# A change to a kernel

A Trainium2 kernel in Tile for eight cores. Each change is traced through the code before it is run; then its result is given, and at the end why.

## The inputs

From the reference program:

~~~python
D_MODEL = 1024
BATCH = 1
SEQ = 1024
DEPTH = 1
HEAD_DIM = 64
SB_HEADS = 8
DIFF_HEADS = 4
SB_WIDTH = SB_HEADS * HEAD_DIM
DIFF_QK_WIDTH = DIFF_HEADS * 2 * HEAD_DIM
DIFF_V_WIDTH = DIFF_HEADS * 2 * HEAD_DIM
N_BRANCHES = 2
IN_WIDTH = 3 * SB_WIDTH + 2 * DIFF_QK_WIDTH + DIFF_V_WIDTH + N_BRANCHES * D_MODEL
D_FF = 4 * D_MODEL
BLOCK_Q = 128
ROPE_THETA = 10000.0
LN_EPS = 1e-5
RMS_EPS = 1e-5
DEEPNORM_ALPHA = (2.0 * DEPTH) ** 0.25
DEEPNORM_BETA = (8.0 * DEPTH) ** -0.25
kernel_name = "hybrid_stickbreak_diffattn_gated_deepnorm"
_drawn_inputs = setup_float32
def setup_float32(seed: int = 0) -> dict:
    key = jax.random.key(0)
    ks = jax.random.split(key, 17)
    f32 = jnp.float32
    def dense(k, shape, fan_in, gain=1.0):
        return jax.random.normal(k, shape, f32) * (fan_in ** -0.5) * gain
    x = jax.random.normal(ks[0], (BATCH, SEQ, D_MODEL), f32)
    w_in = dense(ks[1], (DEPTH, D_MODEL, IN_WIDTH), D_MODEL)
    col_gain = np.ones((IN_WIDTH,), np.float32)
    col_gain[2 * SB_WIDTH:3 * SB_WIDTH] = DEEPNORM_BETA
    v_b_start = 3 * SB_WIDTH + 2 * DIFF_QK_WIDTH
    col_gain[v_b_start:v_b_start + DIFF_V_WIDTH] = DEEPNORM_BETA
    w_in = w_in * jnp.asarray(col_gain)
    w_branch_a = dense(ks[2], (DEPTH, SB_WIDTH, D_MODEL), SB_WIDTH, DEEPNORM_BETA)
    w_branch_b = dense(ks[3], (DEPTH, DIFF_V_WIDTH, D_MODEL), DIFF_V_WIDTH, DEEPNORM_BETA)
    w_out = dense(ks[4], (DEPTH, D_MODEL, D_MODEL), D_MODEL, DEEPNORM_BETA)
    lambda_q1 = 0.1 * jax.random.normal(ks[5], (DEPTH, HEAD_DIM), f32)
    lambda_k1 = 0.1 * jax.random.normal(ks[6], (DEPTH, HEAD_DIM), f32)
    lambda_q2 = 0.1 * jax.random.normal(ks[7], (DEPTH, HEAD_DIM), f32)
    lambda_k2 = 0.1 * jax.random.normal(ks[8], (DEPTH, HEAD_DIM), f32)
    subln_gain = 1.0 + 0.02 * jax.random.normal(ks[9], (DEPTH, 2 * HEAD_DIM), f32)
    ln1_gain = 1.0 + 0.02 * jax.random.normal(ks[10], (DEPTH, D_MODEL), f32)
    ln1_bias = 0.02 * jax.random.normal(ks[11], (DEPTH, D_MODEL), f32)
    w_ff1 = dense(ks[12], (DEPTH, D_MODEL, D_FF), D_MODEL, DEEPNORM_BETA)
    w_ff2 = dense(ks[13], (DEPTH, D_FF, D_MODEL), D_FF, DEEPNORM_BETA)
    ln2_gain = 1.0 + 0.02 * jax.random.normal(ks[14], (DEPTH, D_MODEL), f32)
    ln2_bias = 0.02 * jax.random.normal(ks[15], (DEPTH, D_MODEL), f32)
    return {"x": x, "w_in": w_in, "w_branch_a": w_branch_a, "w_branch_b": w_branch_b, "w_out": w_out,
            "lambda_q1": lambda_q1, "lambda_k1": lambda_k1, "lambda_q2": lambda_q2, "lambda_k2": lambda_k2,
            "subln_gain": subln_gain, "ln1_gain": ln1_gain, "ln1_bias": ln1_bias,
            "w_ff1": w_ff1, "w_ff2": w_ff2, "ln2_gain": ln2_gain, "ln2_bias": ln2_bias}
def setup_float32(seed=0):
    import zlib
    import numpy as np
    out = dict(_drawn_inputs(seed))
    spreads = {}
    factors = {'lambda_q1': 200.0,
     'lambda_k1': 5.066,
     'lambda_q2': 7.383,
     'lambda_k2': 8.0,
     'subln_gain': 27.045,
     'ln1_gain': 8.082,
     'ln1_bias': 7.798,
     'ln2_gain': 23.935,
     'ln2_bias': 23.699,
     'w_branch_a': 2.901}
    for name, (base, spread) in spreads.items():
        noise = np.random.default_rng([zlib.crc32(name.encode()), seed]).standard_normal(out[name].shape)
        drawn = base * np.exp(spread * noise) if base else spread * noise
        out[name] = __import__('jax').numpy.asarray(drawn.astype(out[name].dtype))
    for name, factor in factors.items():
        out[name] = (out[name] * factor).astype(out[name].dtype)
    return out
def setup_inputs():
    return {k: jnp.asarray(v).astype(jnp.bfloat16) for k, v in setup_float32(0).items()}
~~~

## The kernel

This version passes the check below.

~~~python
import math
import numpy as np
import ml_dtypes
from concourse import bass, mybir
from concourse.libnrt import CoreAddress, get_dma_mask_from_physical
from concourse.replica_groups import logical_to_physical_core_id
_ALL = ("core_a", "core_b", "hbm")
BF = mybir.dt.bfloat16
F32 = mybir.dt.float32
ACT = mybir.ActivationFunctionType
ALU = mybir.AluOpType
AX = mybir.AxisListType
ALPHA = 2.0 ** 0.25
EPS = 1e-5
LAM_INIT = 0.8 - 0.6 * math.exp(0.0)
NEG = -1.0e30
def input_shard_spec():
    return {}
def _route(arm, rank):
    phys = logical_to_physical_core_id(arm.logical - arm.logical % 8 + rank, arm.node_id_4)
    to = CoreAddress.from_physical(phys)
    return to.pnc, to.rid, get_dma_mask_from_physical(arm.pa.phys, phys)
def _arrivals(arm, ranks):
    first = arm.logical - arm.logical % 8
    masks = [get_dma_mask_from_physical(logical_to_physical_core_id(first + rank, arm.node_id_4), arm.pa.phys) for rank in ranks]
    return sum(bin(mask).count("1") for mask in masks)
def _consts():
    i = np.arange(128)
    ident = np.eye(128)
    k, q = i[:, None], i[None, :]
    m_incl = np.where(k <= q, 0.0, NEG)
    ntri = np.where(k >= q, -1.0, 0.0)
    nstr = np.where(k < q, -1.0, 0.0)
    perm = np.zeros((128, 128))
    for h in (0, 64):
        for m in range(32):
            perm[h + m + 32, h + m] = -1.0
            perm[h + m, h + m + 32] = 1.0
    mats = np.stack([ident, m_incl, ntri, nstr, perm], axis=1)
    inv = 10000.0 ** (-np.arange(0, 64, 2, dtype=np.float32) / np.float32(64))
    ang = np.arange(1024, dtype=np.float32)[None, :] * inv.astype(np.float32)[:, None]
    cos, sin = np.cos(ang), np.sin(ang)
    cs = np.stack([np.concatenate([cos, cos, cos, cos]), np.concatenate([sin, sin, sin, sin])], axis=1)
    cs[:64] *= 0.125
    return mats.astype(ml_dtypes.bfloat16), cs.astype(ml_dtypes.bfloat16)
class Tri:
    def __init__(self, tile):
        self.tile = tile
    def __getitem__(self, key):
        _, b, q = key
        at = 1024 * b - 64 * b * (b - 1) - 128 * b
        return self.tile[:, at + q.start:at + q.stop]
def kernel(tc, ins, outs):
    nc = tc.nc
    out = outs[0]
    groups = [list(range(8))]
    mats_np, cs_np = _consts()
    mats_d = nc.inline_tensor(mats_np, name="own_mats")
    cs_d = nc.inline_tensor(cs_np, name="own_cossin")
    x_d = ins["x"][0]
    win_d = ins["w_in"][0]
    pid_s = nc.sync.partition_id()
    pid_a = nc.scalar.partition_id()
    sync_dep = mybir.DependencyInfo(mybir.DependencyClass.Sync, mybir.DependencyReason.DATA)
    def kp(ap):
        return ap.rearrange("(t p) c -> p t c", p=128)
    bulk = []
    later = []
    def load(out, in_, after=None):
        d = nc.sync.dma_start(out=out, in_=in_)
        if after is not None:
            tc.add_manual_dep(d.ins, after.ins.name, sync_dep, reason="exchange first")
        if len(bulk) >= 3:
            tc.add_manual_dep(d.ins, bulk[-3].ins.name, sync_dep, reason="pace")
        bulk.append(d)
    def issue(n, after=None):
        for dst, src in later[:n]:
            load(dst, src, after)
            after = None
        del later[:n]
    with (
        tc.sbuf_pool(name="pers", bufs=1) as pers,
        tc.sbuf_pool(name="share", bufs=1) as share,
        tc.sbuf_pool(name="late", bufs=1) as late,
        tc.psum_pool(name="ps", bufs=1) as ps,
        tc.manual_schedule(engines={mybir.EngineType.PE, mybir.EngineType.Activation, mybir.EngineType.DVE, mybir.EngineType.SP, mybir.EngineType.Pool}),
    ):
        mats = pers.tile([128, 5, 128], BF, name="mats")
        ident = mats[:, 0, :]
        xrow = pers.tile([128, 1024], BF, name="xrow")
        wbra = share.tile([128, 4, 1024], BF, name="wbra", offset=0)
        wbrb = share.tile([128, 4, 1024], BF, name="wbrb", offset=8192)
        wout = share.tile([128, 8, 1024], BF, name="wout", offset=16384)
        wff1 = pers.tile([128, 8, 4096], BF, name="wff1")
        wff2a = pers.tile([128, 4, 1024], BF, name="wff2a")
        lnp = pers.tile([128, 4, 1024], BF, name="lnp")
        lncol = pers.tile([128, 2, 8], BF, name="lncol")
        lncol_f = pers.tile([128, 2, 8], F32, name="lncol_f")
        sublg = pers.tile([128, 1], BF, name="sublg")
        sublg_f = pers.tile([128, 1], F32, name="sublg_f")
        lam4 = pers.tile([128, 4, 64], BF, name="lam4")
        lamt = pers.tile([128, 8], F32, name="lamt")
        lamp = pers.tile([128, 2, 64], F32, name="lamp")
        mhalf = pers.tile([128, 4], F32, name="mhalf")
        nc.gpsimd.memset(mhalf[:], -0.5)
        epst = pers.tile([128, 1], F32, name="epst")
        nc.gpsimd.memset(epst[:], EPS)
        g_send = [pers.tile([128, 8, 128], BF, name=f"g_send{g}") for g in range(2)]
        g_recv = [pers.tile([128, 8, 128], BF, name=f"g_recv{g}") for g in range(2)]
        ya_send = pers.tile([128, 8, 64], BF, name="ya_send")
        ya_recv = pers.tile([128, 8, 64], BF, name="ya_recv")
        yd_send = pers.tile([128, 8, 128], BF, name="yd_send")
        yd_recv = pers.tile([128, 8, 128], BF, name="yd_recv")
        vd_recv = pers.tile([128, 8, 64], BF, name="vd_recv")
        xT = late.tile([128, 8, 1024], BF, name="xT", offset=0)
        wG = late.tile([128, 8, 256], BF, name="wG", offset=16384)
        coll_cm = tc.collective(replica_groups=groups, shared_outs=[g_recv[0][:], g_recv[1][:], yd_recv[:], ya_recv[:], vd_recv[:]], sems=5)
        coll = coll_cm.__enter__()
        def a2a(n, dst, src):
            inc = coll.remote_dma_broadcast_einops(dst[:], src[:], remote_sem=coll.sems[n], rearrange="R p S f -> S p R f")
            coll.wait_inc(coll.sems[n], inc, acquire=[dst[:]])
            return coll.last_trigger
        def mm(shape=(128, 512), dtype=F32):
            return ps.tile(list(shape), dtype, name="mm", tag="mm", bufs=6)
        def keep_warm(n, src=None):
            src = xrow[:, 0:512] if src is None else src
            spare = mm()
            for _ in range(n):
                nc.tensor.matmul(spare[:], src[:, 0:128], src, start=True, stop=True)
        with tc.sbuf_pool(name="ph1", bufs=1) as p1:
            wA = p1.tile([128, 8, 256], BF, name="wA")
            wV = p1.tile([128, 8, 128], BF, name="wV")
            vd_send = p1.tile([128, 8, 64], BF, name="vd_send")
            sq2 = p1.tile([128, 1024], BF, name="sq2")
            skA = p1.tile([128, 1024], BF, name="skA")
            kz = p1.tile([128, 1024], BF, name="kz")
            dq = p1.tile([128, 1024], BF, name="dq")
            dk = p1.tile([128, 1024], BF, name="dk")
            vv = p1.tile([128, 8, 193], BF, name="vv")
            cs = p1.tile([128, 2, 1024], BF, name="cs")
            draw = p1.tile([128, 1024], BF, name="draw")
            dt1 = p1.tile([128, 512], BF, name="dt1")
            dt2 = p1.tile([128, 512], BF, name="dt2")
            m2 = p1.tile([128, 2, 8], F32, name="m2")
            negmb = p1.tile([128, 8], BF, name="negmb")
            rl = p1.tile([128, 8], F32, name="rl")
            st = p1.tile([128, 16], F32, name="st")
            px_cm = tc.sbuf_pool(name="px", bufs=1)
            px = px_cm.__enter__()
            x_sb = px.tile([128, 8, 1024], BF, name="x_sb")
            nc.vector.memset(dt1[:], 0.0)
            keep_warm(6, dt1[:])
            nc.vector.memset(kz[64:128, :], 0.0)
            nc.gpsimd.memset(dq[64:128, :], 0.0)
            nc.gpsimd.memset(dk[64:128, :], 0.0)
            nc.gpsimd.memset(dk[64:65, :], 1.0)
            nc.vector.memset(vv[:, :, 192:193], 1.0)
            def wcol(pid, base, w):
                return kp(win_d[:, bass.ds(pid * w + base, w)])
            def xload(i):
                nc.sync.dma_start(out=x_sb[:, i, :], in_=x_d[i * 128:(i + 1) * 128, :])
            nc.scalar.dma_start(out=mats[:, 0:1, :], in_=mats_d[:, 0:1, :])
            nc.scalar.activation(out=rl[:, 0:1], in_=mhalf[:, 0:1], func=ACT.Softplus)
            for i in range(4):
                xload(i)
            nc.sync.dma_start(out=wA[:, :, 0:64], in_=wcol(pid_s, 0, 64))
            nc.sync.dma_start(out=wA[:, :, 64:128], in_=wcol(pid_s, 512, 64))
            xload(4)
            nc.sync.dma_start(out=wA[:, :, 128:192], in_=wcol(pid_s, 1536, 64))
            nc.sync.dma_start(out=wA[:, :, 192:256], in_=wcol(pid_s, 2048, 64))
            for i in range(5, 8):
                xload(i)
            nc.sync.dma_start(out=mats[:, 1:5, :], in_=mats_d[:, 1:5, :])
            nc.sync.dma_start(out=cs[:], in_=cs_d[:])
            nc.sync.dma_start(out=wV[:, :, 0:64], in_=wcol(pid_s, 1024, 64))
            nc.sync.dma_start(out=wV[:, :, 64:128], in_=wcol(pid_s, 2560, 64))
            nc.sync.dma_start(out=wG[:], in_=wcol(pid_s, 3072, 256))
            for n, nm in enumerate(("lambda_q1", "lambda_k1", "lambda_q2", "lambda_k2")):
                nc.sync.dma_start(out=lam4[:, n, :], in_=ins[nm][0:1, :].broadcast_to([128, 64]))
            nc.sync.dma_start(out=sublg[:], in_=ins["subln_gain"].rearrange("o d -> d o"))
            nc.sync.dma_start(out=lncol[:, 0, :], in_=ins["ln1_gain"][0].rearrange("(t p) -> p t", p=128))
            nc.sync.dma_start(out=lncol[:, 1, :], in_=ins["ln1_bias"][0].rearrange("(t p) -> p t", p=128))
            nc.sync.dma_start(out=xrow[:], in_=x_d[bass.ds(pid_s * 128, 128), :])
            wb, wa, wo, w1, w2 = (kp(ins[nm][0]) for nm in ("w_branch_b", "w_branch_a", "w_out", "w_ff1", "w_ff2"))
            for dst, src in ((wbrb, wb), (wbra, wa)):
                for c in range(2):
                    later.append((dst[:, 2 * c:2 * c + 2, :], src[:, 2 * c:2 * c + 2, :]))
            for c in range(4):
                later.append((wout[:, 2 * c:2 * c + 2, :], wo[:, 2 * c:2 * c + 2, :]))
            for c in range(16):
                later.append((wff1[:, :, c * 256:(c + 1) * 256], w1[:, :, c * 256:(c + 1) * 256]))
            for n, nm in enumerate(("ln1_gain", "ln1_bias", "ln2_gain", "ln2_bias")):
                later.append((lnp[:, n, :], ins[nm][0:1, :].broadcast_to([128, 1024])))
            for c in range(2):
                later.append((wff2a[:, 2 * c:2 * c + 2, :], w2[:, 2 * c:2 * c + 2, :]))
            issue(17)
            def xpose(i):
                tp = mm((128, 8, 128), BF)
                for t in range(8):
                    nc.tensor.transpose(tp[:, t, :], x_sb[:, i, t * 128:(t + 1) * 128], ident)
                cols = slice(i * 128, (i + 1) * 128)
                if i == 4:
                    nc.scalar.copy(out=xT[:, :, cols], in_=tp[:])
                elif i == 7:
                    nc.scalar.copy(out=xT[:, 0:4, cols], in_=tp[:, 0:4, :])
                    nc.vector.tensor_copy(out=xT[:, 4:8, cols], in_=tp[:, 4:8, :])
                else:
                    nc.vector.tensor_copy(out=xT[:, :, cols], in_=tp[:])
            def proj_s(h):
                hs = slice(h * 512, (h + 1) * 512)
                pa = mm()
                for t in range(8):
                    nc.tensor.matmul(pa[:], wA[:, t, 0:128], xT[:, t, hs], start=t == 0, stop=t == 7)
                nc.scalar.activation(out=sq2[0:64, hs], in_=pa[0:64, :], func=ACT.Copy, scale=0.125)
                nc.vector.tensor_copy(out=kz[0:64, hs], in_=pa[64:128, :])
                nc.vector.tensor_copy(out=sq2[64:128, hs], in_=sq2[0:64, hs])
            def key_steps(h):
                lo, hi = max(128, 512 * h), 512 * (h + 1)
                nc.vector.tensor_copy(out=skA[0:64, hi - 512:hi], in_=kz[0:64, hi - 512:hi])
                nc.vector.tensor_scalar(out=skA[64:128, lo - 128:hi - 128], in0=kz[0:64, lo:hi], scalar1=-1.0, scalar2=None, op0=ALU.mult)
            def proj_d(h):
                hs = slice(h * 512, (h + 1) * 512)
                pd = mm()
                for t in range(8):
                    nc.tensor.matmul(pd[:], wA[:, t, 128:256], xT[:, t, hs], start=t == 0, stop=t == 7)
                nc.scalar.copy(out=draw[:, hs], in_=pd[:])
            def rope(h):
                hs = slice(h * 512, (h + 1) * 512)
                pr = mm()
                nc.tensor.matmul(pr[:], mats[:, 4, :], draw[:, hs], start=True, stop=True)
                (nc.gpsimd if h == 0 else nc.vector).tensor_tensor(out=dt1[:], in0=draw[:, hs], in1=cs[:, 0, hs], op=ALU.mult)
                nc.vector.tensor_tensor(out=dt2[:], in0=pr[:], in1=cs[:, 1, hs], op=ALU.mult)
                nc.vector.tensor_tensor(out=dq[0:64, hs], in0=dt1[0:64, :], in1=dt2[0:64, :], op=ALU.add)
                nc.vector.tensor_tensor(out=dk[0:64, hs], in0=dt1[64:128, :], in1=dt2[64:128, :], op=ALU.add)
            def cols(b, h):
                return max(128 * b, 512 * h), 512 * (h + 1)
            def keep(block, op):
                nc.gpsimd.affine_select(out=block, in_=block, pattern=[[1, 128]], compare_op=op, fill=0.0, base=0, channel_multiplier=-1)
            def pass_a(b, h):
                lo, hi = cols(b, h)
                n = hi - lo
                z = mm()
                nc.tensor.matmul(z[:, 0:n], kz[:, 128 * b:128 * b + 128], sq2[:, lo:hi], start=True, stop=True)
                nc.scalar.activation(out=sp[:, b, lo:hi], in_=z[:, 0:n], func=ACT.Softplus)
                if lo == 128 * b:
                    keep(sp[:, b, lo:lo + 128], ALU.is_gt)
            def pass_1(i, c):
                n = min(512, 128 * (i + 1) - 512 * c)
                last = 512 * c + n == 128 * (i + 1)
                zz = mm()
                nc.tensor.matmul(zz[:, 0:n], dq[:, i * 128:(i + 1) * 128], dk[:, 512 * c:512 * c + n], start=True, stop=not last)
                if last:
                    nc.tensor.matmul(zz[:, n - 128:n], mats[:, 1, :], ident, start=False, stop=True)
                nc.vector.tensor_reduce(out=m2[:, c, i:i + 1], in_=zz[:, 0:n], axis=AX.X, op=ALU.max, negate=True)
            def rowmax_a(h):
                fs = slice(4 * h, 4 * h + 4)
                if h == 0:
                    nc.vector.tensor_copy(out=negmb[:, fs], in_=m2[:, 0, fs])
                else:
                    nc.vector.tensor_tensor(out=negmb[:, fs], in0=m2[:, 0, fs], in1=m2[:, 1, fs], op=ALU.min)
            def rowmax_b(h):
                mr = mm()
                for i in range(4):
                    nc.tensor.matmul(mr[64:65, i * 128:(i + 1) * 128], negmb[:, 4 * h + i:4 * h + i + 1], ident, start=True, stop=True, tile_position=(0, 64))
                nc.vector.tensor_copy(out=dq[64:65, h * 512:(h + 1) * 512], in_=mr[64:65, :])
            def values(i):
                pv = mm()
                for t in range(8):
                    nc.tensor.matmul(pv[:, 0:128], xT[:, t, i * 128:(i + 1) * 128], wV[:, t, :], start=t == 0, stop=t == 7)
                nc.vector.tensor_copy(out=vv[:, i, 0:128], in_=pv[:, 0:128])
            def trade_values():
                nc.vector.tensor_copy(out=vd_send[:], in_=vv[:, :, 64:128])
                got = set()
                for arm in tc.SwitchCoreId([mybir.EngineType.Pool]):
                    peer = arm.logical % 8 ^ 1
                    pnc, rid, mask = _route(arm, peer)
                    coll.remote_dma(vd_recv[:], vd_send[:], remote_sem=coll.sems[4], pid=pnc, routing_id=rid, dma_engine_mask=mask)
                    got.add(_arrivals(arm, [peer]))
                (inc,) = got
                coll.wait_inc(coll.sems[4], inc, acquire=[vd_recv[:]])
            P = [ps.tile([128, 512], F32, name=f"P{h}", tag=f"acc{h}", bufs=1) for h in range(2)]
            def chain(b, h):
                lo, hi = cols(b, h)
                base = 512 * h
                diag = lo == 128 * b
                first = diag and hi - lo == 128
                if not first:
                    plo, _ = cols(b + 1, h)
                    nc.tensor.matmul(P[h][:, plo - base:512], mats[:, 3, :], sp[:, b + 1, plo:hi], start=False, stop=False, skip_group_check=True)
                    nc.tensor.matmul(P[h][:, plo - base:512], skA[:, 128 * b:128 * b + 128], sq2[:, plo:hi], start=False, stop=True, skip_group_check=True)
                if diag:
                    nc.tensor.matmul(P[h][:, lo - base:lo - base + 128], kz[:, 128 * b:128 * b + 128], sq2[:, lo:lo + 128], start=first, stop=False, skip_group_check=True)
                nc.tensor.matmul(P[h][:, lo - base:512], mats[:, 2, :], sp[:, b, lo:hi], start=False, stop=True, skip_group_check=True)
                nc.scalar.activation(out=aT[:, b, lo:hi], in_=P[h][:, lo - base:512], func=ACT.Exp)
                if diag:
                    keep(aT[:, b, lo:lo + 128], ALU.is_gt)
            def pass_2(b, h):
                lo, hi = cols(b, h)
                n = hi - lo
                z = mm()
                nc.tensor.matmul(z[:, 0:n], dk[:, 128 * b:128 * b + 128], dq[:, lo:hi], start=True, stop=True)
                nc.scalar.activation(out=pT[:, b, lo:hi], in_=z[:, 0:n], func=ACT.Exp)
                if lo == 128 * b:
                    keep(pT[:, b, lo:lo + 128], ALU.is_ge)
            def av_d(i):
                po = mm()
                for b in range(i + 1):
                    nc.tensor.matmul(po[:, 0:129], pT[:, b, i * 128:(i + 1) * 128], vv[:, b, 64:193], start=b == 0, stop=b == i)
                nc.vector.reciprocal(out=rl[:, i:i + 1], in_=po[:, 128:129])
                return nc.vector.tensor_scalar(out=yd_send[:, i, :], in0=po[:, 0:128], scalar1=rl[:, i:i + 1], scalar2=None, op0=ALU.mult)
            def av_s(h):
                po = mm((128, 4, 64))
                for j in range(4):
                    i = 4 * h + j
                    for b in range(i + 1):
                        nc.tensor.matmul(po[:, j, :], aT[:, b, i * 128:(i + 1) * 128], vv[:, b, 0:64], start=b == 0, stop=b == i)
                nc.scalar.copy(out=ya_send[:, 4 * h:4 * h + 4, :], in_=po[:])
            def gate_pieces(g, h, k):
                hs = slice(h * 512, (h + 1) * 512)
                held = {}
                def piece(t0):
                    if t0 == 0:
                        held["p"] = mm()
                    pg = held["p"]
                    for t in range(t0, t0 + k):
                        nc.tensor.matmul(pg[:], wG[:, t, g * 128:(g + 1) * 128], xT[:, t, hs], start=t == 0, stop=t == 7)
                    if t0 + k == 8:
                        gt = p1.tile([128, 512], F32, name="gt", tag="draw")
                        nc.scalar.activation(out=gt[:], in_=pg[:], func=ACT.Tanh, scale=0.5)
                        return nc.vector.tensor_scalar(out=g_send[g][:, 4 * h:4 * h + 4, :], in0=gt[:].rearrange("p (s f) -> p s f", s=4), scalar1=0.5, scalar2=0.5, op0=ALU.mult, op1=ALU.add)
                return [lambda t0=t0: piece(t0) for t0 in range(0, 8, k)]
            for i in range(4):
                xpose(i)
            proj_s(0)
            xpose(4)
            proj_d(0)
            for i in range(5, 8):
                xpose(i)
            px_cm.__exit__(None, None, None)
            p1b_cm = tc.sbuf_pool(name="p1b", bufs=1, reuse_waits="tile")
            p1b = p1b_cm.__enter__()
            sp, aT, pT = (Tri(p1b.tile([128, 4608], BF, name=nm)) for nm in ("sp", "aT", "pT"))
            for b in (3, 2, 1, 0):
                pass_a(b, 0)
            rope(0)
            proj_s(1)
            proj_d(1)
            key_steps(0)
            pass_a(7, 1)
            pass_a(6, 1)
            pass_a(5, 1)
            pass_1(0, 0)
            pass_a(4, 1)
            rope(1)
            pass_1(1, 0)
            pass_a(3, 1)
            key_steps(1)
            values(0)
            pass_1(2, 0)
            pass_a(2, 1)
            pass_1(3, 0)
            rowmax_a(0)
            pass_a(1, 1)
            values(1)
            pass_a(0, 1)
            pass_1(4, 0)
            pass_1(4, 1)
            values(2)
            rowmax_b(0)
            chain(7, 1)
            values(3)
            pass_1(5, 0)
            chain(6, 1)
            chain(3, 0)
            values(4)
            pass_1(5, 1)
            chain(5, 1)
            chain(2, 0)
            values(5)
            pass_2(0, 0)
            pass_1(6, 0)
            chain(4, 1)
            values(6)
            pass_1(6, 1)
            pass_2(1, 0)
            chain(1, 0)
            pass_1(7, 0)
            chain(3, 1)
            values(7)
            pass_1(7, 1)
            trade_values()
            chain(0, 0)
            pass_2(2, 0)
            gp = gate_pieces(0, 0, 2) + gate_pieces(0, 1, 2)
            chain(2, 1)
            rowmax_a(1)
            nc.vector.tensor_tensor(out=lamp[:], in0=lam4[:, 0:4:2, :], in1=lam4[:, 1:4:2, :], op=ALU.mult)
            nc.vector.tensor_reduce(out=lamt[:, 0:2], in_=lamp[:], axis=AX.X, op=ALU.add)
            nc.vector.tensor_copy(out=sublg_f[:], in_=sublg[:])
            nc.vector.tensor_copy(out=lncol_f[:], in_=lncol[:])
            pass_2(3, 0)
            gp[0]()
            nc.gpsimd.tensor_scalar(out=xrow[:], in0=xrow[:], scalar1=ALPHA, scalar2=None, op0=ALU.mult)
            rowmax_b(1)
            chain(1, 1)
            nc.scalar.activation(out=lamt[:, 2:4], in_=lamt[:, 0:2], func=ACT.Exp)
            av_s(0)
            pass_2(0, 1)
            pass_2(1, 1)
            chain(0, 1)
            nc.vector.tensor_tensor(out=lamt[:, 4:5], in0=lamt[:, 2:3], in1=lamt[:, 3:4], op=ALU.subtract)
            nc.vector.tensor_scalar(out=lamt[:, 5:6], in0=lamt[:, 4:5], scalar1=LAM_INIT, scalar2=-1.0, op0=ALU.add, op1=ALU.mult)
            nlam = lamt[:, 5:6]
            pass_2(2, 1)
            gp[1]()
            pass_2(3, 1)
            nc.vector.tensor_copy(out=vv[:, :, 128:192], in_=vd_recv[:])
            av_d(0)
            av_d(1)
            pass_2(4, 1)
            gp[2]()
            av_s(1)
            a2a(3, ya_recv, ya_send)
            pass_2(5, 1)
            pass_2(6, 1)
            pass_2(7, 1)
            av_d(2)
            av_d(3)
            gp[3]()
            for i in range(4, 8):
                last = av_d(i)
            a2a(2, yd_recv, yd_send)
            issue(3, last)
            for f in gp[4:]:
                f()
            a2a(0, g_recv[0], g_send[0])
            yy = p1.tile([128, 2, 4, 128], F32, name="yy", tag="cs")
            y, ysq = yy[:, 0], yy[:, 1]
            yn = p1.tile([128, 4, 128], BF, name="yn", tag="dt1")
            ybT = p1.tile([128, 4, 128], BF, name="ybT", tag="dt2")
            yaT = p1.tile([128, 8, 128], BF, name="yaT", tag="sq2")
            for c in (0, 64):
                nc.vector.scalar_tensor_tensor(out=y[:, :, c:c + 64], in0=yd_recv[:, 1:8:2, 64 - c:128 - c], scalar=nlam, in1=yd_recv[:, 0:8:2, c:c + 64], op0=ALU.mult, op1=ALU.add)
            nc.vector.tensor_tensor(out=ysq, in0=y, in1=y, op=ALU.mult)
            nc.vector.tensor_reduce(out=st[:, 0:4], in_=ysq, axis=AX.X, op=ALU.add)
            nc.vector.tensor_scalar(out=st[:, 4:8], in0=st[:, 0:4], scalar1=1.0 / 128, scalar2=EPS, op0=ALU.mult, op1=ALU.add)
            nc.gpsimd.tensor_tensor(out=st[:, 8:12], in0=st[:, 4:8], in1=mhalf[:], op=ALU.pow)
            gate_pieces(1, 0, 8)[0]()
            tpa = mm((128, 8, 128), BF)
            yar = ya_recv[:].rearrange("p r f -> p (r f)")
            for hh in range(4):
                nc.tensor.transpose(tpa[:, hh, :], yar[:, hh * 128:(hh + 1) * 128], ident)
            nc.scalar.copy(out=yaT[:, 0:4, :], in_=tpa[:, 0:4, :])
            for hh in range(4):
                nc.vector.tensor_scalar(out=yn[:, hh, :], in0=y[:, hh, :], scalar1=st[:, 8 + hh:9 + hh], scalar2=None, op0=ALU.mult)
            last = gate_pieces(1, 1, 8)[0]()
            a2a(1, g_recv[1], g_send[1])
            issue(len(later), last)
            p1b_cm.__exit__(None, None, None)
            def yb_turn():
                tpb = mm((128, 8, 128), BF)
                for hh in range(4):
                    nc.tensor.transpose(tpb[:, hh, :], yn[:, hh, :], ident)
                nc.vector.tensor_scalar(out=ybT[:], in0=tpb[:, 0:4, :], scalar1=sublg_f[:, 0:1], scalar2=1.0 - LAM_INIT, op0=ALU.mult, op1=ALU.mult)
            mT = late.tile([128, 8, 128], BF, name="mT", offset=16384)
            pAB = {}
            for nm, w, yT in (("A", wbra, yaT), ("B", wbrb, ybT)):
                for dd in range(2):
                    if (nm, dd) == ("A", 1):
                        yb_turn()
                    pp = mm((128, 4, 128))
                    pAB[nm, dd] = pp
                    for j in range(4):
                        dcol = slice((2 * j + dd) * 128, (2 * j + dd + 1) * 128)
                        for e in range(4):
                            nc.tensor.matmul(pp[:, j, :], w[:, e, dcol], yT[:, e, :], start=e == 0, stop=e == 3)
            def row_banks():
                halves = [ps.tile([128, 512], F32, name=f"rows{n}", tag=f"acc{n}", bufs=1) for n in range(2)]
                return [(halves[0], 0, 512), (halves[1][:, 0:256], 512, 256), (mm((128, 256)), 768, 256)]
            pm = row_banks()
            for pp, lo, n in pm:
                nc.tensor.matmul(pp[:, 0:n], ident, xrow[:, lo:lo + n], start=True, stop=False)
            tA = [late.tile([128, 4, 128], BF, name=f"tA{dd}", offset=12288 + 2048 * dd) for dd in range(2)]
            tB = [late.tile([128, 4, 128], BF, name=f"tB{dd}", offset=13312 + 2048 * dd) for dd in range(2)]
            for dd in range(2):
                nc.vector.tensor_tensor(out=tA[dd][:], in0=pAB["A", dd][:], in1=g_recv[dd][:, 0:4, :], op=ALU.mult)
            for dd in range(2):
                nc.vector.tensor_tensor(out=tB[dd][:], in0=pAB["B", dd][:], in1=g_recv[dd][:, 4:8, :], op=ALU.mult)
                nc.vector.tensor_tensor(out=mT[:, 4 * dd:4 * dd + 4, :], in0=tA[dd][:], in1=tB[dd][:], op=ALU.add)
        coll_cm.__exit__(None, None, None)
        with tc.sbuf_pool(name="ph2", bufs=1, reuse_waits="tile") as p2:
            wff2b = p2.tile([128, 20, 1024], BF, name="wff2b")
            for c in range(10):
                load(wff2b[:, 2 * c:2 * c + 2, :], w2[:, 4 + 2 * c:6 + 2 * c, :])
            def rstd(mv, between=lambda: None):
                nc.scalar.activation(out=mv[:, 3:4], in_=mv[:, 1:2], func=ACT.Sqrt, bias=epst[:])
                between()
                nc.vector.reciprocal(out=mv[:, 2:3], in_=mv[:, 3:4])
                nc.vector.scalar_tensor_tensor(out=mv[:, 3:4], in0=mv[:, 0:1], scalar=-1.0, in1=mv[:, 2:3], op0=ALU.mult, op1=ALU.mult)
            def normed_back(dst, banks, mv):
                for pp, lo, n in banks[1:]:
                    nc.scalar.activation(out=dst[:, lo - 512:lo - 512 + n], in_=pp[:, 0:n], func=ACT.Identity, bias=mv[:, 3:4], scale=mv[:, 2:3])
            bs1 = p2.tile([128, 4, 6], F32, name="bs1")
            nc.scalar.activation(out=bs1[:, 0, 0:1], in_=epst[:], func=ACT.Sqrt)
            def bank_stats(bs, banks):
                for q, (k, h) in enumerate(((0, 0), (0, 256), (1, 0), (2, 0))):
                    nc.vector.bn_stats(out=bs[:, q, :], in_=banks[k][0][:, h:h + 256])
            for dd in range(2):
                for pp, lo, n in pm:
                    for j in range(4):
                        nc.tensor.matmul(pp[:, 0:n], mT[:, 4 * dd + j, :], wout[:, 2 * j + dd, lo:lo + n], start=False, stop=dd == 1 and j == 3)
            bank_stats(bs1, pm)
            keep_warm(7)
            mv1 = p2.tile([128, 4], F32, name="mv1")
            nc.vector.bn_aggr(out=mv1[:, 0:2], in_=bs1[:].rearrange("p a b -> p (a b)"))
            rstd(mv1)
            xhat = late.tile([128, 1024], BF, name="xhat", offset=18432)
            nc.vector.tensor_scalar(out=xhat[:, 0:512], in0=pm[0][0][:], scalar1=mv1[:, 0:1], scalar2=mv1[:, 2:3], op0=ALU.subtract, op1=ALU.mult)
            normed_back(xhat[:, 512:1024], pm, mv1)
            x1T = late.tile([128, 8, 128], BF, name="x1T", offset=8192)
            for ts in ((0, 1, 2, 3), (4, 5, 6), (7,)):
                tpx = mm((128, 4, 128), BF)
                for j, t in enumerate(ts):
                    nc.tensor.transpose(tpx[:, j, :], xhat[:, t * 128:(t + 1) * 128], ident)
                for j, t in enumerate(ts):
                    if t in (4, 5, 6):
                        nc.scalar.activation(out=x1T[:, t, :], in_=tpx[:, j, :], func=ACT.Identity, scale=lncol_f[:, 0, t:t + 1], bias=lncol_f[:, 1, t:t + 1])
                    else:
                        nc.vector.tensor_scalar(out=x1T[:, t, :], in0=tpx[:, j, :], scalar1=lncol_f[:, 0, t:t + 1], scalar2=lncol_f[:, 1, t:t + 1], op0=ALU.mult, op1=ALU.add)
            xa2 = late.tile([128, 1024], BF, name="xa2", offset=10240)
            wff2c = share.tile([128, 8, 1024], BF, name="wff2c", offset=16384)
            for c in range(4):
                load(wff2c[:, 2 * c:2 * c + 2, :], w2[:, 24 + 2 * c:26 + 2 * c, :])
            hT = late.tile([128, 32, 128], BF, name="hT", offset=0)
            def squared_relu(ph, f, n):
                hr = p2.tile([128, 4, 128], BF, name="hr", tag="hr", bufs=2)
                nc.scalar.activation(out=hr[:, 0:n, :], in_=ph, func=ACT.Relu)
                nc.vector.tensor_tensor(out=hT[:, f:f + n, :], in0=hr[:, 0:n, :], in1=ph, op=ALU.mult)
            first = [mm((128, 1, 128)), mm((128, 1, 128))] + [ps.tile([128, 1, 128], F32, name=f"first{n}", tag=f"acc{n}", bufs=1) for n in range(2)]
            for t in (0, 4, 1, 5, 2, 3, 6, 7):
                for f in range(4):
                    nc.tensor.matmul(first[f][:, 0, :], wff1[:, t, f * 128:(f + 1) * 128], x1T[:, t, :], start=t == 0, stop=t == 7)
            for f in range(4):
                squared_relu(first[f][:], f, 1)
            for c in range(1, 8):
                ph = mm((128, 4, 128))
                for j in range(4):
                    f = 4 * c + j
                    for t in range(8):
                        nc.tensor.matmul(ph[:, j, :], wff1[:, t, f * 128:(f + 1) * 128], x1T[:, t, :], start=t == 0, stop=t == 7)
                squared_relu(ph[:], 4 * c, 4)
                if c in (1, 2):
                    nc.scalar.activation(out=lnp[:, c - 1, :], in_=lnp[:, c - 1, :], func=ACT.Copy, scale=ALPHA)
                if c == 4:
                    nc.vector.tensor_tensor(out=xa2[:], in0=xhat[:], in1=lnp[:, 0, :], op=ALU.mult)
                if c == 5:
                    nc.vector.tensor_tensor(out=xa2[:], in0=xa2[:], in1=lnp[:, 1, :], op=ALU.add)
            bs2 = p2.tile([128, 4, 6], F32, name="bs2")
            pf = row_banks()
            for f0, f1 in ((0, 8), (8, 16), (16, 24), (24, 32)):
                for pp, lo, n in pf:
                    for f in range(f0, f1):
                        w = wff2a[:, f, lo:lo + n] if f < 4 else wff2b[:, f - 4, lo:lo + n] if f < 24 else wff2c[:, f - 24, lo:lo + n]
                        nc.tensor.matmul(pp[:, 0:n], hT[:, f, :], w, start=f == 0, stop=f == 31)
                        if f == 24:
                            nc.tensor.matmul(pp[:, 0:n], ident, xa2[:, lo:lo + n], start=False, stop=False)
            bank_stats(bs2, pf)
            mv2 = p2.tile([128, 4], F32, name="mv2")
            t0 = p2.tile([128, 512], F32, name="t0")
            xh2 = p2.tile([128, 512], BF, name="xh2")
            parts = ((0, 256), (256, 512), (512, 1024))
            o_mine = [p2.tile([128, hi - lo], BF, name=f"o_mine{lo}") for lo, hi in parts]
            nc.vector.bn_aggr(out=mv2[:, 0:2], in_=bs2[:].rearrange("p a b -> p (a b)"))
            def gained(lo, hi):
                nc.vector.scalar_tensor_tensor(out=t0[:, lo:hi], in0=pf[0][0][:, lo:hi], scalar=mv2[:, 0:1], in1=lnp[:, 2, lo:hi], op0=ALU.subtract, op1=ALU.mult)
            def scaled(k, lo, hi):
                nc.vector.scalar_tensor_tensor(out=o_mine[k][:], in0=t0[:, lo:hi], scalar=mv2[:, 2:3], in1=lnp[:, 3, lo:hi], op0=ALU.mult, op1=ALU.add)
            rstd(mv2, lambda: gained(0, 256))
            normed_back(xh2, pf, mv2)
            scaled(0, 0, 256)
            gained(256, 512)
            scaled(1, 256, 512)
            nc.vector.tensor_tensor(out=xh2[:], in0=xh2[:], in1=lnp[:, 2, 512:1024], op=ALU.mult)
            nc.vector.tensor_tensor(out=o_mine[2][:], in0=xh2[:], in1=lnp[:, 3, 512:1024], op=ALU.add)
            o_all = [share.tile([128, 8, hi - lo], BF, name=f"o_all{lo}", offset=16 * lo) for lo, hi in parts]
            sides = ((1, 2, 3), (4, 5, 6, 7))
            with tc.collective(replica_groups=groups, shared_outs=[o[:] for o in o_all], sems=6) as cc:
                for arm in tc.SwitchCoreId([mybir.EngineType.Pool]):
                    rank = arm.logical % 8
                    if rank:
                        pnc, rid, mask = _route(arm, 0)
                        for k in range(3):
                            cc.remote_dma(o_all[k][:, rank, :], o_mine[k][:], remote_sem=cc.sems[2 * k + rank // 4], pid=pnc, routing_id=rid, dma_engine_mask=mask)
                    else:
                        cc.wait_entry_barrier(synchronizes=[o[:] for o in o_all])
                        for k in range(3):
                            for side, ranks in enumerate(sides):
                                cc.wait_inc(cc.sems[2 * k + side], _arrivals(arm, ranks), acquire=[o_all[k][:, ranks[0]:ranks[-1] + 1, :]])
            with tc.If(pid_s == 0):
                for k, (lo, hi) in enumerate(parts):
                    nc.sync.dma_start(out=out[0, 0:128, lo:hi], in_=o_mine[k][:])
                for k, (lo, hi) in enumerate(parts):
                    for ranks in sides:
                        r0, r1 = ranks[0], ranks[-1] + 1
                        nc.sync.dma_start(out=out[0, 128 * r0:128 * r1, lo:hi].rearrange("(r p) f -> p r f", p=128), in_=o_all[k][:, r0:r1, :])
~~~

## The check

Each version is built for the chip and then run in the instruction-level simulator with its race detector on. The run must end, and the outputs must be finite and agree with the reference within bounds. A version can fail by a data race, a semaphore race, a deadlock, NaN or inf, wrong values, a read of memory that it has not written, or a refusal by the build. The simulator fills memory that was never written with NaN and refuses most reads of bytes that still belong to an earlier tile. Tile gives a tile its slot at its first write; tiles of one tag take their slots in the order in which the code first writes them, while other ready work may be reordered; a deadlock over slots is found when the kernel is built.

## Change 1, to the kernel above

~~~diff
--- before.py
+++ after.py
@@ -114,8 +114,6 @@
         vd_recv = pers.tile([128, 8, 64], BF, name="vd_recv")
         xT = late.tile([128, 8, 1024], BF, name="xT", offset=0)
         wG = late.tile([128, 8, 256], BF, name="wG", offset=16384)
-        coll_cm = tc.collective(replica_groups=groups, shared_outs=[g_recv[0][:], g_recv[1][:], yd_recv[:], ya_recv[:], vd_recv[:]], sems=5)
-        coll = coll_cm.__enter__()
         def a2a(n, dst, src):
             inc = coll.remote_dma_broadcast_einops(dst[:], src[:], remote_sem=coll.sems[n], rearrange="R p S f -> S p R f")
             coll.wait_inc(coll.sems[n], inc, acquire=[dst[:]])
@@ -145,9 +143,6 @@
             negmb = p1.tile([128, 8], BF, name="negmb")
             rl = p1.tile([128, 8], F32, name="rl")
             st = p1.tile([128, 16], F32, name="st")
-            px_cm = tc.sbuf_pool(name="px", bufs=1)
-            px = px_cm.__enter__()
-            x_sb = px.tile([128, 8, 1024], BF, name="x_sb")
             nc.vector.memset(dt1[:], 0.0)
             keep_warm(6, dt1[:])
             nc.vector.memset(kz[64:128, :], 0.0)
@@ -157,19 +152,18 @@
             nc.vector.memset(vv[:, :, 192:193], 1.0)
             def wcol(pid, base, w):
                 return kp(win_d[:, bass.ds(pid * w + base, w)])
-            def xload(i):
-                nc.sync.dma_start(out=x_sb[:, i, :], in_=x_d[i * 128:(i + 1) * 128, :])
+            def xload(i, n):
+                nc.sync.dma_start_transpose(out=xT[:, :, i * 128:(i + n) * 128], in_=x_d[i * 128:(i + n) * 128, :])
             nc.scalar.dma_start(out=mats[:, 0:1, :], in_=mats_d[:, 0:1, :])
             nc.scalar.activation(out=rl[:, 0:1], in_=mhalf[:, 0:1], func=ACT.Softplus)
-            for i in range(4):
-                xload(i)
-            nc.sync.dma_start(out=wA[:, :, 0:64], in_=wcol(pid_s, 0, 64))
-            nc.sync.dma_start(out=wA[:, :, 64:128], in_=wcol(pid_s, 512, 64))
-            xload(4)
-            nc.sync.dma_start(out=wA[:, :, 128:192], in_=wcol(pid_s, 1536, 64))
-            nc.sync.dma_start(out=wA[:, :, 192:256], in_=wcol(pid_s, 2048, 64))
-            for i in range(5, 8):
-                xload(i)
+            def wload(n, base):
+                nc.sync.dma_start(out=wA[:, :, 64 * n:64 * n + 64], in_=wcol(pid_s, base, 64))
+            wload(0, 0)
+            wload(1, 512)
+            xload(0, 4)
+            wload(2, 1536)
+            wload(3, 2048)
+            xload(4, 4)
             nc.sync.dma_start(out=mats[:, 1:5, :], in_=mats_d[:, 1:5, :])
             nc.sync.dma_start(out=cs[:], in_=cs_d[:])
             nc.sync.dma_start(out=wV[:, :, 0:64], in_=wcol(pid_s, 1024, 64))
@@ -194,18 +188,8 @@
             for c in range(2):
                 later.append((wff2a[:, 2 * c:2 * c + 2, :], w2[:, 2 * c:2 * c + 2, :]))
             issue(17)
-            def xpose(i):
-                tp = mm((128, 8, 128), BF)
-                for t in range(8):
-                    nc.tensor.transpose(tp[:, t, :], x_sb[:, i, t * 128:(t + 1) * 128], ident)
-                cols = slice(i * 128, (i + 1) * 128)
-                if i == 4:
-                    nc.scalar.copy(out=xT[:, :, cols], in_=tp[:])
-                elif i == 7:
-                    nc.scalar.copy(out=xT[:, 0:4, cols], in_=tp[:, 0:4, :])
-                    nc.vector.tensor_copy(out=xT[:, 4:8, cols], in_=tp[:, 4:8, :])
-                else:
-                    nc.vector.tensor_copy(out=xT[:, :, cols], in_=tp[:])
+            coll_cm = tc.collective(replica_groups=groups, shared_outs=[g_recv[0][:], g_recv[1][:], yd_recv[:], ya_recv[:], vd_recv[:]], sems=5)
+            coll = coll_cm.__enter__()
             def proj_s(h):
                 hs = slice(h * 512, (h + 1) * 512)
                 pa = mm()
@@ -329,14 +313,8 @@
                         nc.scalar.activation(out=gt[:], in_=pg[:], func=ACT.Tanh, scale=0.5)
                         return nc.vector.tensor_scalar(out=g_send[g][:, 4 * h:4 * h + 4, :], in0=gt[:].rearrange("p (s f) -> p s f", s=4), scalar1=0.5, scalar2=0.5, op0=ALU.mult, op1=ALU.add)
                 return [lambda t0=t0: piece(t0) for t0 in range(0, 8, k)]
-            for i in range(4):
-                xpose(i)
             proj_s(0)
-            xpose(4)
             proj_d(0)
-            for i in range(5, 8):
-                xpose(i)
-            px_cm.__exit__(None, None, None)
             p1b_cm = tc.sbuf_pool(name="p1b", bufs=1, reuse_waits="tile")
             p1b = p1b_cm.__enter__()
             sp, aT, pT = (Tri(p1b.tile([128, 4608], BF, name=nm)) for nm in ("sp", "aT", "pT"))
~~~

### Trace

1. The diff, hunk by hunk.
   - Hunk 1 deletes `coll_cm = tc.collective(...)` and its `__enter__` before `a2a`.
   - Hunk 2 deletes pool `px` and tile `x_sb` (16 KiB per partition).
   - Hunk 3 replaces `xload(i)` by `xload(i, n)`, a `dma_start_transpose` on SP into `xT`, called as (0, 4) and (4, 4). The `wA` loads become `wload(n, base)` and move in the order.
   - Hunk 4 deletes `xpose` and enters the collective after `issue(17)`, with the same five shared tiles and `sems=5`.
   - Hunk 5 deletes the eight `xpose` calls (eight `mm` tiles, the PSUM evacuations) and `px_cm.__exit__`.

2. Names. `a2a` and `trade_values` use `coll` as a closure variable of `kernel`. The first call that touches it is `trade_values()`, far below the new `coll = coll_cm.__enter__()`. `x_sb`, `px` and `xpose` have no remaining use in the shown code. `mats[:, 0:1, :]` is still loaded; `ident` now has its first reader in `pass_1`. That closes.

3. Shapes and bytes of the transpose. For `xload(0, 4)` the source is `x_d[0:512, :]`, [512, 1024] bf16, and the destination is `xT[:, :, 0:512]`, [128, 8, 512]. Both hold 524288 elements. `xload(4, 4)` covers rows 512 to 1023 and columns 512 to 1023. Together every byte of `xT` is written once. The old code put `x_sb[:, i, t*128:(t+1)*128]` transposed at `xT[:, t, cols]`, that is feature t*128 + p at partition p, slot t. Does the new form give the same map? A transposed source has 1024 rows folded on 128 partitions with t as the next dimension; filling by 128-row blocks gives the same (t p) order. The builder's fold is not printed, so this remains the main residual risk.

4. Legality of the transpose. The Trainium skill's DMA page asks for HWDGE, an SBUF destination, a 2-byte dtype, partitions a multiple of 16 and 32-byte alignment. SP issues it; `x` is bf16 by `setup_inputs`; `xT` has 128 partitions. `late` places `xT` at offset 0; slot t starts 2048*t bytes further and the second half adds 1024 bytes, all multiples of 32. Nothing is accumulated or cast.

5. Do two transposes corrupt each other? The skill's warning is about different descriptor streams. Both are issued from `nc.sync`, so they belong to one stream; the only ACT DMA is the plain `mats[:, 0:1, :]`. Plain DMAs beside a transpose need nothing by the same page. Their destinations in `xT` are disjoint column ranges, so no order between the two is needed.

6. Transposes against remote writes. The skill's hang page describes a hard DMA hang when a transpose is in flight with remote writes, semaphore-only ones included. With the collective entered at the old place, its ready signals would precede the transposes in program order. Now both transposes are traced first and the collective after them. Tile serializes transposes against remote-DMA sends and collective computes, so this core's later sends wait for the transposes. Can a peer's data arrive early? This collective's sends that carry data, `remote_dma` and the broadcast, read `vd_send`, `ya_send`, `yd_send` and `g_send`. Each of these is computed from this core's `xT`, and a sender needs the receivers ready through the collective's entry. No transpose appears after entry. Whether the ready signal itself is held behind an unfinished transpose is not printed; the order of the code favours it.

7. Scope of the collective. It was entered before pool `ph1` and left after it; now it is entered inside `with ... as p1` and `coll_cm.__exit__` still runs after that block ends. Is the crossed nesting harmful? The shared tiles are all in `pers`, which outlives both scopes, and the semaphores are not pool memory. `vd_send` in `p1` is released at the same point relative to the exit as before. No printed line ties the collective to the pool stack.

8. Semaphores. `sems=5`, indices 0 to 3 for `a2a` and 4 for the value trade, are unchanged, with each used once. Pool executes the entry after the `dq` and `dk` memsets rather than before; these do not touch the shared tiles. Every rank runs the same order, so no rank awaits a signal that depends on its own later work.

9. Memory of the removed pool. `p1b` formerly took the bytes that `px` had left; its three 4608-element tiles need 27648 bytes at the same stack place, and `x_sb` needed only 16384. The peak does not grow. The removed waits protected `x_sb` readers, which no longer exist. `sp`, `aT` and `pT` are written by `pass_a`, `chain` and `pass_2` before the matmuls that read them, as in unchanged lines.

10. Readers of `xT`. First trip: `proj_s(0)` reads `xT[:, t, 0:512]` for t = 0..7, all from the first transpose. Middle: `proj_s(1)` reads 512:1024 from the second. Last: the gates and `values(7)` read inside these ranges. Tile tracks each read against the DMA's write and waits for its completion. `mT`, `tA`, `hT` overlay `late` only later and after those reads, unaffected.

11. PSUM slots. Eight early `mm` tiles vanish. The long-held gate tile opens in `gp[0]` and closes in `gp[3]`; the tiles between them keep their sequence. `P[0]` and `P[1]` are in their own tags, and `chain(3, 0)` and `chain(7, 1)` still begin with `start=True` on 128 columns, clearing the bank's bits, so no earlier content of a bank matters.

12. `wload` maps 0, 1, 2, 3 to bases 0, 512, 1536, 2048 at columns 0, 64, 128, 192, the same as before.

13. Weighing. No race, slot cycle or unwritten read follows from the lines. The riskiest new access is the folded transpose into `xT[:, :, 0:512]`, closed by matching element counts, the 2-byte dtype and SP issue; next is the crossed collective scope, where the tiles in `pers` outlive both. A build refusal of the three-dimensional destination or of the scope order would be the likeliest failure, but the forecast is a pass.

Verdict before the run: it passes the check (chance of passing: 73 in 100).

### Result

The version passed the check.

## Why change 1 passed

A near version failed with a data race:

~~~text
   bass_rust.RaceCondition: Serialization hazard on a cycle of cores: each core sends the next a remote DMA, all can be in flight at once, and on each core one crossbar transpose can be in flight together with the DMA that arrives and the one it sends.
   core 0 > core 1: I-143 (complete once core 1's semaphore $255 >= 12); core 1's transpose I-182 (complete once core 1's semaphore $117 >= 16)
   core 1 > core 0: I-143 (complete once core 0's semaphore $255 >= 8); core 0's transpose I-182 (complete once core 0's semaphore $117 >= 16)
~~~

From that version to this one:

~~~diff
--- before.py
+++ after.py
@@ -115,6 +115,4 @@
         xT = late.tile([128, 8, 1024], BF, name="xT", offset=0)
         wG = late.tile([128, 8, 256], BF, name="wG", offset=16384)
-        coll_cm = tc.collective(replica_groups=groups, shared_outs=[g_recv[0][:], g_recv[1][:], yd_recv[:], ya_recv[:], vd_recv[:]], sems=5)
-        coll = coll_cm.__enter__()
         def a2a(n, dst, src):
             inc = coll.remote_dma_broadcast_einops(dst[:], src[:], remote_sem=coll.sems[n], rearrange="R p S f -> S p R f")
@@ -191,4 +189,6 @@
                 later.append((wff2a[:, 2 * c:2 * c + 2, :], w2[:, 2 * c:2 * c + 2, :]))
             issue(17)
+            coll_cm = tc.collective(replica_groups=groups, shared_outs=[g_recv[0][:], g_recv[1][:], yd_recv[:], ya_recv[:], vd_recv[:]], sems=5)
+            coll = coll_cm.__enter__()
             def proj_s(h):
                 hs = slice(h * 512, (h + 1) * 512)
~~~

The change could most easily have broken where two crossbar transposes into `xT` meet the traffic of `tc.collective`. The skill's hang page gives the rule, and the message restates it: remote writes that close a cycle of cores, semaphore-only ones included, must not be in flight while each core's crossbar transpose can be.

The near version differs only in where `coll_cm = tc.collective(...)` and `coll = coll_cm.__enter__()` stand: before the `xload` calls instead of after `issue(17)`. Its message names I-143 on cores 0 and 1, each completing on the other core's semaphore $255, and transpose I-182 on each core. The message does not name the source line of I-143, but I-143 is numbered before I-182, and the collective's entry is the only remote traffic traced before the `xload` calls.

With the entry traced after both `xload` calls, the signals come behind the transposes, and Tile serializes transposes against remote sends. A peer's entry signal may still arrive while this core transposes, but that peer has then finished its own transposes, so the cycle of cores cannot close. Data sends come later still: they are computed from `xT`. The ordering wait itself is not printed; the pass supports it. In the kernel before the change the early entry was harmless because `xload` was a plain DMA and PE transposed.

On a chip. No chip run of this version is shown, and a pass in the simulator leaves that open.

The trace in hindsight. Step 6 decided it: "Now both transposes are traced first and the collective after them." Its doubt, whether the ready signal is held behind an unfinished transpose, rested on an unprinted line; the near message and the pass settle it for the checker.

Step 11's claim that `chain(3, 0)` and `chain(7, 1)` begin with `start=True` on 128 columns holds: in both, `first` is true.

Step 3's guess about the fold is settled by the pass, as are step 7's crossed scopes.

To carry over. When a plain load becomes a crossbar transpose in a kernel with collectives, check that the collective's entry signals, not only its data sends, come after the transposes on every core.
